# A change to a kernel

A Trainium2 kernel in raw Bass. Each change is traced through the code before it is run; then its result is given, and at the end why.

## The inputs

From the reference program:

~~~python
D_MODEL = 1024
BATCH = 1
SEQ = 512
DEPTH = 2
CHUNK = 64
Q_BLOCK = 128
N_MIXERS = 2
FOX_HEADS = 16
FOX_HEAD_DIM = D_MODEL // FOX_HEADS
HGRN_EXPAND = 128
HGRN_HEADS = D_MODEL // HGRN_EXPAND
HGRN_HEAD_DIM = HGRN_EXPAND
D_FF = -(-8 * D_MODEL // (3 * 256)) * 256
N_FOX = (DEPTH + 1) // 2
N_HGRN = DEPTH // 2
EPS = 1e-6
NORM_EPS = 1e-6
SB_HEADS = 8
SB_HEAD_DIM = 64
SB_WIDTH = SB_HEADS * SB_HEAD_DIM
POOL_WINDOWS = (2, 4, 8, 16)
POOL_GROUPS = len(POOL_WINDOWS)
POOL_WIDTH = D_MODEL - SB_WIDTH
POOL_GROUP_DIM = POOL_WIDTH // POOL_GROUPS
EVEN_IN_WIDTH = 3 * SB_WIDTH + POOL_WIDTH
EVEN_MIX_WIDTH = SB_WIDTH + POOL_WIDTH
GLA_HEADS = 4
GLA_KEY_WIDTH = D_MODEL // 2
GLA_VALUE_WIDTH = D_MODEL
GLA_KEY_DIM = GLA_KEY_WIDTH // GLA_HEADS
GLA_VALUE_DIM = GLA_VALUE_WIDTH // GLA_HEADS
GLA_GATE_RANK = 16
GLA_TAU = 16.0
ODD_IN_WIDTH = 2 * GLA_KEY_WIDTH + 2 * GLA_VALUE_WIDTH + GLA_GATE_RANK
FFN_HIDDEN = 2816
CONV_WIDTH = 3
N_EVEN = (DEPTH + 1) // 2
def setup_inputs(seed=0):
    out = dict(first_inputs(seed))
    for name, value in second_inputs(seed + 1).items():
        if name != "x":
            out[name + "_2"] = value
    return out
def setup_inputs(seed=0):
    import zlib
    import numpy as np
    out = dict(_drawn_inputs(seed))
    spreads = {}
    factors = {'hgrn_gnorm': 4.157,
     'mix_norm_even_2': 6.95,
     'sb_q_gain_2': 8.0,
     'sb_k_gain_2': 8.0,
     'mix_norm_odd_2': 5.328,
     'gla_b_a_2': 32.794,
     'gla_o_gain_2': 24.482,
     'ffn_norm_2': 5.411,
     'ffn_conv_b_2': 8.0}
    for name, (base, spread) in spreads.items():
        noise = np.random.default_rng([zlib.crc32(name.encode()), seed]).standard_normal(out[name].shape)
        drawn = base * np.exp(spread * noise) if base else spread * noise
        out[name] = __import__('jax').numpy.asarray(drawn.astype(out[name].dtype))
    for name, factor in factors.items():
        out[name] = (out[name] * factor).astype(out[name].dtype)
    return out
~~~

## The kernel

This version passes the check below. Parts that the changes do not touch are left out, as marked.

~~~python
from contextlib import ExitStack, contextmanager
import concourse.bass as bass
import numpy as np
from concourse import mybir
F32 = mybir.dt.float32
F32R = mybir.dt.float32r
U32 = mybir.dt.uint32
ACT = mybir.ActivationFunctionType
ALU = mybir.AluOpType
AX_X = mybir.AxisListType.X
P = 128
T = 512
TT = T // P
D = 1024
DT = D // P
FF = 2816
FT = FF // P
# ... lines 18 to 21 left out
EPS = 1e-6
# ... lines 23 to 53 left out
COL, _at = {}, 0
for _name, _n in (
    ("gain", 8 * DT), ("mix_even", DT), ("ffn_norm0", DT), ("mix_odd", DT), ("ffn_norm1", DT),
    ("fox_b", 1), ("lb_table", 3 * DT), ("hgrn_norm", 1), ("sb_q", 1), ("sb_k", 1), ("pool_scale", 4),
    ("gla_b", 4), ("gla_norm", 2), ("onehot", FOX_HEADS), ("conv0", 4 * 2 * FT), ("conv1", 4 * 2 * FT),
):
    COL[_name] = _at
    _at += _n
N_COLS = _at
PRE_GAIN = [COL["gain"], COL["gain"] + 2 * DT, COL["gain"] + 4 * DT, COL["gain"] + 6 * DT,
            COL["mix_even"], COL["ffn_norm0"], COL["mix_odd"], COL["ffn_norm1"]]
POST_GAIN = [COL["gain"] + DT, COL["gain"] + 3 * DT, COL["gain"] + 5 * DT, COL["gain"] + 7 * DT]
# ... lines 66 to 68 left out
def build(nc, io, stop=8):
# ... lines 70 to 75 left out
    with ExitStack() as ctx:
# ... lines 77 to 86 left out
        def sem(name):
            name = SHARED.get(name, (name,))[0]
            if name not in sems:
                sems[name] = ctx.enter_context(nc.semaphore(name))
            return sems[name]
        CREDITED = ("fx_out", "fx_turned", "hg_rstd", "hg_st", "hg_on", "hg_qe", "hg_lv", "hg_ms", "hg_lvl", "hg_scs", "hg_acc",
                    "hg_o", "hg_ds", "hg_sts", "hg_outh", "hg_out")
        def wait(eng, name, value):
            if isinstance(value, int) and value < 1:
                return
            of, base = SHARED.get(name, (name, 0))
            eng.wait_ge(sem(name), value + base + (of in CREDITED))
# ... lines 99 to 113 left out
        cols = fixed("cols", [P, N_COLS])
        ident = fixed("ident", [P, P])
        ones = fixed("ones", [P, P])
# ... lines 117 to 138 left out
        ps = [ctx.enter_context(nc.psum_tensor(f"bank{i}", [P, T], F32)) for i in range(8)]
# ... lines 140 to 144 left out
        mix_hi = nc.alloc_sbuf_tensor_at("mix_hi", [P, DT, T], F32R, offset=mix_at)
        mix_lo = nc.alloc_sbuf_tensor_at("mix_lo", [P, DT, T], F32R, offset=mix_at + 4 * DT * T)
# ... lines 147 to 157 left out
        def convert_dve(dve, slot, u, size):
            dve.wait_ge(sem("hi_ready"), u + 1)
            nc.vector.tensor_tensor(w_lo[:, slot, 0:size], raw[:, slot % 2, 0:size],
                                    w_hi[:, slot, 0:size].bitcast(F32), ALU.subtract).then_inc(sem("split_ready"), 1)
# ... lines 162 to 202 left out
        def act_square(act, q, i, par, src):
            if not isinstance(i, int) or 9 * q + i > 0:
                act.wait_ge(sem("sq_added"), 9 * q + i)
            nc.scalar.activation(sq[:, par, :], src, ACT.Square).then_inc(sem("sq_ready"), 1)
# ... lines 207 to 214 left out
        def pe_sum(pe, q):
            pe.wait_ge(sem("sq_added"), 9 * q + 9)
            nc.tensor.matmul(ps[7][:], ones[:], sq_sum[:], start=True, stop=True).then_inc(sem("ms_ready"), 1)
        def act_rstd(act, q):
            act.wait_ge(sem("ms_ready"), q + 1)
            nc.scalar.activation(ln_ms[:], ps[7][:], ACT.Ln, bias=EPS, scale=1.0 / D).then_inc(sem("ln_ready"), 1)
            act.wait_ge(sem("ln_ready"), q + 1)
            nc.scalar.activation(rstd[:], ln_ms[:], ACT.Exp, scale=-0.5).then_inc(sem("rstd_ready"), 1)
        def norm_dve(dve, s):
            q = PRE_SUM[s]
            dve.wait_ge(sem("rstd_ready"), q + 1)
            for i in range(DT + 1):
                if i < DT:
# ... lines 228 to 230 left out
                    nc.vector.scalar_tensor_tensor(tmp[:, i % 2, :], h[:, i, :], cols[:, g:g + 1], rstd[:], ALU.mult,
                                                   ALU.mult).then_inc(sem("xn_ready"), 1)
                if i:
                    k = i - 1
                    dve.wait_ge(sem("xhi_ready"), DT * s + k + 1)
                    nc.vector.tensor_tensor(x_lo[:, k, :], tmp[:, k % 2, :], x_hi[:, k, :].bitcast(F32),
                                            ALU.subtract).then_inc(sem("x_ready"), 1)
# ... lines 238 to 277 left out
        def end_dve(dve, s):
            if s < 4:
# ... lines 280 to 282 left out
                for i in range(DT + 2):
                    if i < DT:
# ... lines 285 to 287 left out
                        nc.vector.scalar_tensor_tensor(post_t[:, i % 2, :], y[:, i, :], cols[:, g:g + 1], rstd[:],
                                                       ALU.mult, ALU.mult).then_inc(sem("post_ready"), 1)
# ... lines 290 to 319 left out
        def act_ffn(act, s):
            f = s // 2
            def up_body(j, u, last):
                for p in range(2):
# ... lines 324 to 330 left out
                    else:
                        m = FT * (f - 2) + ft
                        cb = COL[f"conv{f - 2}"]
                        act.wait_ge(sem("gated_ready"), n + 2)
                        for half, buf in enumerate((conv_a, conv_g)):
                            used(act, u + 2 * p + half)
                            idx = 2 * ft + half
                            nc.scalar.activation(buf[:], ps[2 * p + half][:], ACT.Identity,
                                                 bias=cols[:, bass.ds(cb + 6 * FT + idx, 1)],
                                                 scale=cols[:, bass.ds(cb + 4 * FT + idx, 1)]).then_inc(sem("tap_ready"), 1)
# ... lines 341 to 354 left out
        def dve_ffn(dve, s):
            f = s // 2
            def up_body(j, u, last):
                for p in range(2):
# ... lines 359 to 361 left out
                    if f >= 2:
                        m = FT * (f - 2) + ft
                        cb = COL[f"conv{f - 2}"]
                        for half, buf in enumerate((conv_a, conv_g)):
                            idx = 2 * ft + half
                            dve.wait_ge(sem("tap_ready"), 2 * m + half + 1)
                            nc.vector.scalar_tensor_tensor(buf[:, 1:T], ps[2 * p + half][:, 0:T - 1],
                                                           cols[:, bass.ds(cb + 2 * FT + idx, 1)], buf[:, 1:T],
                                                           ALU.mult, ALU.add).then_inc(sem("tap1_ready"), 1)
                            dve.wait_ge(sem("tap1_ready"), 2 * m + half + 1)
                            ins = nc.vector.scalar_tensor_tensor(buf[:, 2:T], ps[2 * p + half][:, 0:T - 2],
                                                                 cols[:, bass.ds(cb + idx, 1)], buf[:, 2:T],
                                                                 ALU.mult, ALU.add)
# ... lines 375 to 383 left out
                    nc.vector.tensor_tensor(gated[:, p, :], silu[:, p, :], second, ALU.mult).then_inc(sem("gated_ready"), 1)
                    dve.wait_ge(sem("ahi_ready"), n + 1)
                    nc.vector.tensor_tensor(a_lo[:, ft, :], gated[:, p, :], a_hi[:, ft, :].bitcast(F32),
                                            ALU.subtract).then_inc(sem("a_ready"), 1)
# ... lines 388 to 397 left out
        def pe_out(pe, s, name, ready):
            def body(j, u, last):
                for c in range(4):
                    bank_free(pe, s, 4 * j + c) if (s, j, c) > (0, 0, 1) else None
                    pe.wait_ge(sem("split_ready"), u + c + 1)
                    for k in range(DT):
                        ready(pe, k)
                        ins = mm3(ps[c % 2][:], [w[:, c, k * P:(k + 1) * P] for w in (w_hi, w_lo)],
                                  [mix_hi[:, k, :], mix_lo[:, k, :]], k == 0, k == DT - 1)
# ... lines 407 to 550 left out
        def act_fox(act):
# ... lines 552 to 555 left out
            b = cols[:, COL["fox_b"]:COL["fox_b"] + 1]
            nc.scalar.activation(g_abs, ps[4][:], ACT.Abs, bias=b).then_inc(sem("fx_ls"), 1)
            act.wait_ge(sem("fx_ls"), 1)
            nc.scalar.activation(g_exp, g_abs, ACT.Exp, scale=-1.0).then_inc(sem("fx_ls"), 1)
            act.wait_ge(sem("fx_ls"), 2)
            nc.scalar.activation(g_abs, g_exp, ACT.Ln, bias=1.0).then_inc(sem("fx_ls"), 1)
            u0 = u_of("fox_qk")
            def exps(head, hd):
                for qt, maxed in ((3, 1), (2, 3), (0, 3), (1, 4)):
# ... lines 565 to 568 left out
                    nc.scalar.activation(prob[:, PROB_AT[qt]:PROB_AT[qt] + n], ps[S_BANK[qt]][:, S_AT[qt]:S_AT[qt] + n],
                                         ACT.Exp, bias=neg_max[:, hd, qt:qt + 1],
# ... lines 571 to 575 left out
            def output(head, hd, m):
                act.wait_ge(sem("fx_pv"), head + 1)
                r = ROWS[hd]
                nc.scalar.activation(mix_hi[r, m, :], ps[7][r, :], ACT.Copy).then_inc(sem("fx_outh"), 1)
            def step(p, par, do_proj, do_mix, last):
# ... lines 581 to 588 left out
                if do_proj:
# ... lines 590 to 592 left out
                    for hd in range(2):
                        nc.scalar.activation(q_hi[hd][ROWS[hd], :], ps[0][ROWS[hd], :], ACT.Copy,
                                             scale=0.125).then_inc(sem("fx_qh"), 1)
# ... lines 596 to 608 left out
        def dve_fox(dve):
# ... lines 610 to 614 left out
            nc.vector.tensor_tensor(gate_lo[:], gate_raw[:], gate_hi[:].bitcast(F32), ALU.subtract).then_inc(sem("fx_gate"), 2)
# ... lines 616 to 619 left out
            b = cols[:, COL["fox_b"]:COL["fox_b"] + 1]
# ... lines 621 to 624 left out
            nc.vector.tensor_tensor(log_f[:], c_sum[:], g_abs, ALU.subtract).then_inc(sem("fx_setup"), 1)
            dve.wait_ge(sem("fx_setup"), 2)
            nc.vector.tensor_tensor_scan(c_sum[:], fox_ones[:], log_f[:], 0.0, ALU.mult, ALU.add).then_inc(sem("fx_setup"), 1)
# ... lines 628 to 630 left out
            nc.vector.tensor_tensor(c_left[:], c_sum[:], c_head[:].bitcast(F32), ALU.subtract).then_inc(sem("fx_setup"), 1)
# ... lines 632 to 640 left out
            def forget(head):
                col = COL["onehot"] + head
                nc.vector.tensor_scalar(c_head[:], c_right[:].bitcast(F32), cols[:, bass.ds(col, 1)], None,
                                        ALU.mult).then_inc(sem("fx_c"), 1)
# ... lines 645 to 650 left out
            def normalise(head, hd):
# ... lines 652 to 654 left out
                for qt in range(TT):
                    sl = slice(PROB_AT[qt], PROB_AT[qt] + P * (qt + 1))
                    ins = nc.vector.tensor_scalar(prob[:, sl], prob[:, sl], rsums[:, hd, qt:qt + 1], None, ALU.mult)
                ins.then_inc(sem("fx_prob"), 1)
            def turned(head):
                for n_, (bank, at, n, to) in enumerate(PT_PARTS):
                    dve.wait_ge(sem("fx_pth"), 3 * head + n_ + 1)
                    ins = nc.vector.tensor_tensor(pt_lo[:, to:to + n], ps[bank][:, at:at + n],
                                                  pt_hi[:, to:to + n].bitcast(F32), ALU.subtract)
                ins.then_inc(sem("fx_pt"), 1)
            def output(head, hd, m):
                dve.wait_ge(sem("fx_outh"), head + 1)
                r = ROWS[hd]
                nc.vector.tensor_tensor(mix_lo[r, m, :], ps[7][r, :], mix_hi[r, m, :].bitcast(F32),
                                        ALU.subtract).then_inc(sem("fx_out"), 1)
            def step(p, par, do_proj, do_mix, last):
# ... lines 671 to 678 left out
                if do_proj:
                    for hd in range(2):
                        r = ROWS[hd]
                        dve.wait_ge(sem("fx_qh"), 2 * p + hd + 1)
                        nc.vector.scalar_tensor_tensor(q_lo[hd][r, :], ps[0][r, :], 0.125, q_hi[hd][r, :].bitcast(F32),
                                                       ALU.mult, ALU.subtract)
# ... lines 685 to 691 left out
                if do_proj:
                    dve.wait_ge(sem("fx_kh"), p + 1)
                    nc.vector.tensor_tensor(k_lo[:], ps[1][:], k_hi[:].bitcast(F32), ALU.subtract).then_inc(sem("fx_qk"), 1)
# ... lines 695 to 700 left out
        def pool_fox(pool):
            pool.wait_ge(sem("tokens_out"), 16)
            def stage(m, first):
# ... lines 704 to 707 left out
                nc.gpsimd.tensor_tensor(vs_lo[:], fv[:, m, :, :], vs_hi[:].bitcast(F32),
                                        ALU.subtract).then_inc(sem("fx_vs"), 1)
# ... lines 710 to 723 left out
        def stage(pool, v, vs, m, tag, used_name, used_per):
# ... lines 725 to 727 left out
            nc.gpsimd.tensor_tensor(vs[1][:], v[:, m, :, :], vs[0][:].bitcast(F32),
                                    ALU.subtract).then_inc(sem(tag + "_vs"), 1)
# ... lines 730 to 738 left out
        hgate = hg_g[:].rearrange("p (m t) -> p m t", m=8)
# ... lines 740 to 757 left out
        ho, hr = (hg.take(n, [P, T])[:] for n in ("ho", "hr"))
# ... lines 759 to 770 left out
            step(9, 1, False, False, True, True, True)
            step(10, 0, False, False, False, True, True)
        def less_middle(ve, out, l):
            if l == 3:
                v = lambda t: t.rearrange("p (g x) -> p g x", x=8)
                return ve.tensor_tensor(v(out), v(hb[:]), v(hb[:])[:, :, 3:4].to_broadcast([P, T // 8, 8]), ALU.subtract)
            b_, d_, half = halves(hb[:], l), halves(out, l), 32 >> l
            ref = b_[:, :, 0, half - 1:half].to_broadcast([P, T // (2 * half), half])
            ve.tensor_tensor(d_[:, :, 1, :], b_[:, :, 1, :], ref, ALU.subtract)
            return ve.tensor_tensor(d_[:, :, 0, :], ref, b_[:, :, 0, :], ALU.subtract)
        def pe_turn_kd(pe, bank, src):
            for tt in range(TT):
                ins = nc.tensor.transpose(ps[bank][:, tt * P:(tt + 1) * P], src[:, tt * P:(tt + 1) * P], ident[:])
            return ins
        def pe_hgrn(pe):
            pe_tokens(pe, 2, "hgrn_v", 16)
            pe.wait_ge(sem("tokens_out"), 32)
            pe_gates(pe, 2, "hgrn_g", 0)
            pe.wait_ge(sem("gates_out"), 8)
            u0 = u_of("hgrn_qf")
            def level(m, l):
                wait(pe, "hg_lvl", 4 * m + l + 1)
                wait(pe, "hg_acc", 4 * m + l - 1)
                key, query = (lx[0], lx[1]) if l == 3 else (lx[l % 2], lx[l % 2])
                for tt in range(TT):
                    sl = slice(tt * P, (tt + 1) * P)
                    ins = mm3(ps[2 + l % 2][:, sl], [x[:, sl] for x in key], [x[:, sl] for x in query], True, True)
                ins.then_inc(sem("hg_lv"), 1)
            def step(p, par, do_proj, do_levels, do_out, do_norm, last):
                m, b, c = p - 1, p - 2, p - 3
                if do_proj:
                    wait(pe, "hg_q", p)
                    pe_unit(pe, 2, 2 * par, u0 + 2 * p, 0)
                if do_out:
# ... lines 805 to 815 stand in the diff
                if do_levels:
                    level(m, 0)
                    level(m, 1)
                    level(m, 2)
                if do_out:
                    wait(pe, "hg_scs", b + 1)
                    wait(pe, "hg_qes", b + 1)
                    wait(pe, "hg_sts", b + 1)
                    wait(pe, "hg_on", b)
                    for tt in range(TT):
                        mm3(ps[7][:, tt * P:(tt + 1) * P], [x[:, tt, :] for x in hvs], [x[:, tt * P:(tt + 1) * P] for x in scs],
                            True, False)
                        for c in (2 * tt, 2 * tt + 1):
                            if c:
                                sl = slice(c * CHUNK, (c + 1) * CHUNK)
                                ins = mm3(ps[7][:, sl], [x[:, c, :] for x in sts], [x[:, sl] for x in qe], False, c == 2 * tt + 1)
# ... lines 832 to 844 stand in the diff
        def act_hgrn(act):
            act.wait_ge(sem("hg_lb"), 1)
            nc.scalar.activation(lbt[:, 1:4, :], lbt[:, 1:4, :], ACT.Exp).then_inc(sem("hg_lbe"), 1)
            act_tokens(act, "hgrn_v", lambda cb, tt: hv[:, 2 * cb:2 * cb + 2, tt, :], 16)
            act_gates(act, "hgrn_g", hgate)
            u0 = u_of("hgrn_qf")
            def step(p, par, do_proj, do_levels, do_out, do_norm, last):
                m, b, c = p - 1, p - 2, p - 3
                ex = lambda out, src, name, **k: nc.scalar.activation(out, src, ACT.Exp, **k).then_inc(sem(name), 1)
                cp = lambda out, src, name: nc.scalar.activation(out, src, ACT.Copy).then_inc(sem(name), 1)
                c0 = lambda: ahead(convert_act, act, "hgrn_qf", 2 * par, u0 + 2 * p, last) if do_proj else None
                c1 = lambda: ahead(convert_act, act, "hgrn_qf", 2 * par + 1, u0 + 2 * p + 1, last) if do_proj else None
                def kd_hi(half):
                    wait(act, "hg_kdt", b + 1)
                    wait(act, "hg_ds", b)
                    cp(kd[0][ROWS[half], half, :, :], ps[4][ROWS[half], :].rearrange("p (t c) -> p t c", t=TT), "hg_kdh")
                def level_hi(n, l, to, src):
                    wait(act, "hg_pr", 5 * m + n + 1)
                    wait(act, "hg_lv", 4 * m + l)
                    cp(to[0][:], src, "hg_prh")
                if do_levels:
                    used(act, u0 + 2 * m)
                    wait(act, "hg_qe", m)
                    cp(hq[:], ps[0][:], "hg_q")
# ... lines 869 to 874 stand in the diff
                    wait(act, "hg_sig", 3 * m + 1)
                    nc.scalar.activation(sg0, sg1, ACT.Ln, bias=1.0).then_inc(sem("hg_sig"), 1)
                if do_out:
                    kd_hi(1)
# ... lines 879 to 894 stand in the diff
                    cp(scs[0][:], sc[:], "hg_sch")
                c0()
                if do_levels:
                    wait(act, "hg_d0", m + 1)
                    ex(dl[0], dl[0], "hg_e")
                    wait(act, "hg_d", 4 * m + 1)
# ... lines 901 to 909 stand in the diff
                if do_out:
# ... lines 911 to 916 stand in the diff
                    ex(sg0, dl[1], "hg_e3", scale=-1.0)
                    wait(act, "hg_e3", m + 1)
                    ex(dl[1], dl[1], "hg_e")
                    level_hi(2, 1, lx[0], pr[0])
# ... lines 921 to 936 stand in the diff
                    cp(qe[0][:], pr[1], "hg_qeh")
            steps4(act, step)
            act_out(act, 2, "hgrn_out")
        def dve_hgrn(dve):
            lt = COL["lb_table"]
            row = lambda r: cols[:, lt + r * DT:lt + (r + 1) * DT]
            dve.wait_ge(sem("x_ready"), 8 * 2 + 8)
            n = [0]
            def link(ins, name="hg_setup"):
                n[0] += 1
                ins.then_inc(sem(name), 1)
                dve.wait_ge(sem(name), n[0])
            link(nc.vector.tensor_tensor(lbt[:, 0, :], row(0), row(1), ALU.max))
            link(nc.vector.tensor_tensor(lbt[:, 0, :], lbt[:, 0, :], row(2), ALU.max))
            for r in range(3):
                ins = nc.vector.tensor_tensor(lbt[:, 1 + r, :], row(r), lbt[:, 0, :], ALU.subtract)
            ins.then_inc(sem("hg_lb"), 1)
            for t in kd:
                nc.vector.memset(t[ROWS[1], 0, :, :].bitcast(F32), 0.0)
                nc.vector.memset(t[ROWS[0], 1, :, :].bitcast(F32), 0.0)
            link(nc.vector.memset(sc[:], 0.0))
            dve.wait_ge(sem("hg_lbe"), 1)
            link(nc.vector.tensor_tensor(lbt[:, 6, :], lbt[:, 1, :], lbt[:, 2, :], ALU.add))
            link(nc.vector.tensor_tensor(lbt[:, 4, :], lbt[:, 6, :], lbt[:, 3, :], ALU.add))
            link(nc.vector.reciprocal(lbt[:, 5, :], lbt[:, 4, :]))
            link(nc.vector.tensor_tensor(lbt[:, 6, :], lbt[:, 6, :], lbt[:, 5, :], ALU.mult))
            link(nc.vector.tensor_scalar(lbt[:, 7, :], lbt[:, 6, :], -1.0, 1.0, ALU.mult, ALU.add))
            dve_ahead_only(dve, "hgrn_v")
            dve_ahead_only(dve, "hgrn_g")
            dve.wait_ge(sem("hg_consts"), 32)
            u0 = u_of("hgrn_qf")
            def step(p, par, do_proj, do_levels, do_out, do_norm, last):
                m, b, c = p - 1, p - 2, p - 3
                tt_ = lambda out, a, c, op, name: nc.vector.tensor_tensor(out, a, c, op).then_inc(sem(name), 1)
                c0 = lambda: ahead(convert_dve, dve, "hgrn_qf", 2 * par, u0 + 2 * p, last) if do_proj else None
                c1 = lambda: ahead(convert_dve, dve, "hgrn_qf", 2 * par + 1, u0 + 2 * p + 1, last) if do_proj else None
                def take(head, l):
                    nc.vector.copy_predicated(sc[:].rearrange("p (t c) -> p t c", t=TT),
                                              lv_mask[:, l:l + 1, :].to_broadcast([P, TT, P]),
                                              ps[2 + l % 2][:].rearrange("p (t c) -> p t c", t=TT)).then_inc(sem("hg_acc"), 1)
                def product(l):
                    wait(dve, "hg_e", 4 * m + l + 1)
                    out, e_ = halves(pr[l % 2], l), halves(dl[l % 2], l)
                    nc.vector.tensor_tensor(out[:, :, 1, :], halves(hq[:], l)[:, :, 1, :], e_[:, :, 1, :], ALU.mult)
                    tt_(out[:, :, 0, :], halves(hk[:], l)[:, :, 0, :], e_[:, :, 0, :], ALU.mult, "hg_pr")
                def level_lo(n, to, src, name="hg_lvl"):
                    wait(dve, "hg_prh", 5 * m + n + 1)
                    ins = nc.vector.tensor_tensor(to[1][:], src, to[0][:].bitcast(F32), ALU.subtract)
                    ins.then_inc(sem(name), 1)
                def f_and_k():
                    wait(dve, "hg_sig", 3 * m + 3)
                    wait(dve, "hg_kd", m)
                    lb = [lbt[:, r, bass.ds(m, 1)] for r in (6, 7)]
                    nc.vector.tensor_scalar(dl[0], sg1, lb[1], lb[0], ALU.mult, ALU.add).then_inc(sem("hg_f"), 1)
                    wait(dve, "hg_f", m + 1)
                    nc.vector.tensor_scalar(hk[:], dl[0], -1.0, 1.0, ALU.mult, ALU.add).then_inc(sem("hg_k"), 1)
                if do_levels:
                    used(dve, u0 + 2 * m + 1)
                    wait(dve, "hg_pr", 5 * m)
                    nc.vector.tensor_scalar(sg0, ps[1][:], -80.0, None, ALU.max).then_inc(sem("hg_fl"), 1)
                if do_out:
                    wait(dve, "hg_lv", 4 * b + 4)
                    wait(dve, "hg_ds", b)
                    wait(dve, "hg_acc", 4 * b + 3)
                    for half in range(2):
                        wait(dve, "hg_kdh", 2 * b + half + 1)
                        r = ROWS[half]
                        ins = nc.vector.tensor_tensor(kd[1][r, half, :, :], ps[4][r, :].rearrange("p (t c) -> p t c", t=TT),
                                                      kd[0][r, half, :, :].bitcast(F32), ALU.subtract)
                        if half == 0:
                            take(b, 3)
                    ins.then_inc(sem("hg_kds"), 1)
                if do_levels:
                    f_and_k()
                if do_out:
                    wait(dve, "hg_qeh", b + 1)
                    wait(dve, "hg_o", b)
                    tt_(qe[1][:], pr[1], qe[0][:].bitcast(F32), ALU.subtract, "hg_qes")
                if do_levels:
                    wait(dve, "hg_lf", m + 1)
                    nc.vector.tensor_scalar(sg1, sg0, LOG_F_MIN, None, ALU.max).then_inc(sem("hg_lfc"), 1)
                    wait(dve, "hg_lfc", m + 1)
                    wait(dve, "hg_eb", m)
                    wait(dve, "hg_d", 4 * m)
                    nc.vector.tensor_tensor_scan(hb[:], scan_mask[:], sg1, 0.0, ALU.mult, ALU.add).then_inc(sem("hg_b"), 1)
# ... lines 1022 to 1038 stand in the diff
                    wait(dve, "hg_lv", 4 * m)
                    level_lo(0, lx[0], pr[0])
                if do_out:
                    wait(dve, "hg_sch", b + 1)
# ... lines 1043 to 1051 stand in the diff
                    wait(dve, "hg_sts", b)
                    for c in range(1, NCH):
                        ds_ = ps[5 + (c - 1) // 4][:, ((c - 1) % 4) * P:((c - 1) % 4 + 1) * P]
                        if c == 1:
                            nc.vector.tensor_copy(st[:, 1, :], ds_).then_inc(sem("hg_st"), 1)
                        else:
                            wait(dve, "hg_st", 7 * b + c - 1)
                            nc.vector.scalar_tensor_tensor(st[:, c, :], st[:, c - 1, :], dec[:, c - 1:c], ds_, ALU.mult,
                                                           ALU.add).then_inc(sem("hg_st"), 1)
                if do_levels:
                    wait(dve, "hg_lvl", 4 * m + 1)
                    product(2)
                c0()
# ... lines 1065 to 1070 stand in the diff
                    level_lo(2, lx[0], pr[0])
                    take(m, 0)
                    wait(dve, "hg_e", 4 * m + 4)
                    wait(dve, "hg_lvl", 4 * m + 2)
                    tt_(pr[1], hq[:], dl[1], ALU.mult, "hg_pr")
# ... lines 1076 to 1087 stand in the diff
                    v = lambda t: t.rearrange("p (g x) -> p g x", x=CHUNK)
                    wait(dve, "hg_ed", m + 1)
                    wait(dve, "hg_lvl", 4 * m + 4)
                    tt_(pr[0], hk[:], dl[0], ALU.mult, "hg_kd")
                    wait(dve, "hg_eb", m + 1)
                    wait(dve, "hg_lq", m + 1)
                    tt_(pr[1], hq[:], sg1, ALU.mult, "hg_qe")
                    take(m, 2)
                    wait(dve, "hg_st", 7 * m)
                    nc.vector.tensor_copy(dec[:], v(sg1)[:, :, CHUNK - 1]).then_inc(sem("hg_dec"), 1)
            steps4(dve, step)
            dve_out(dve, 2, "hgrn_out")
        def pool_hgrn(pool):
            pool.wait_ge(sem("x_ready"), 8 * 2 + 1)
            nc.gpsimd.dma_start(lv_mask[:], io["lv_mask"]).then_inc(sem("hg_consts"), 16)
            nc.gpsimd.dma_start(scan_mask[:], io["scan_mask"]).then_inc(sem("hg_consts"), 16)
            pool.wait_ge(sem("tokens_out"), 32)
            def head(m):
                wait(pool, "hg_b", m + 1)
                wait(pool, "hg_pr", 5 * m)
                less_middle(nc.gpsimd, dl[1], 1).then_inc(sem("hg_d"), 1)
                wait(pool, "hg_pr", 5 * m + 1)
                less_middle(nc.gpsimd, dl[0], 2).then_inc(sem("hg_d"), 1)
                wait(pool, "hg_pr", 5 * m + 2)
                less_middle(nc.gpsimd, dl[1], 3).then_inc(sem("hg_d"), 1)
                wait(pool, "hg_pr", 5 * m + 3)
                v = lambda t: t.rearrange("p (g x) -> p g x", x=CHUNK)
                last_b = v(hb[:])[:, :, CHUNK - 1:CHUNK].to_broadcast([P, NCH, CHUNK])
                nc.gpsimd.tensor_tensor(v(dl[0]), last_b, v(hb[:]), ALU.subtract).then_inc(sem("hg_d"), 1)
                stage(pool, hv, hvs, m, "hg", "hg_o", 1)
# ... lines 1118 to 1133 left out
        s_ones = sb.take("ones", [P, T])
# ... lines 1135 to 1202 left out
        def act_sb(act):
# ... lines 1204 to 1208 left out
            for i in range(4):
                wait(act, "sb_mixed", i + 1)
                c = COL["pool_scale"] + i
                nc.scalar.activation(B[i % 2], ps[4 + i][:], ACT.Copy, scale=cols[:, c:c + 1]).then_inc(sem("sb_pscaled"), 1)
                wait(act, "sb_pscaled", i + 1)
                wait(act, "sb_pool_out", i)
                nc.scalar.activation(mix_hi[:, 4 + i, :], B[i % 2], ACT.Copy).then_inc(sem("sb_phi"), 1)
            u0 = u_of("sb_qk")
            def rstd_of(bank, n, out):
                wait(act, "sb_ms", n)
                nc.scalar.activation(out, ps[bank][:], ACT.Ln, bias=EPS, scale=1.0 / SB_DIM).then_inc(sem("sb_ln"), 1)
                wait(act, "sb_ln", n)
                nc.scalar.activation(out, out, ACT.Exp, scale=-0.5).then_inc(sem("sb_rstd"), 1)
            def front(head):
# ... lines 1223 to 1230 left out
                nc.scalar.activation(s_prob[:], s_abs[:], ACT.Exp, scale=-1.0).then_inc(sem("sb_e"), 1)
                wait(act, "sb_e", head + 1)
                nc.scalar.activation(s_abs[:], s_prob[:], ACT.Ln, bias=1.0).then_inc(sem("sb_l"), 1)
# ... lines 1234 to 1241 left out
            def output(head, hd, m):
                wait(act, "sb_pv", head + 1)
                r = ROWS[hd]
                nc.scalar.activation(mix_hi[r, m, :], ps[7][r, :], ACT.Copy).then_inc(sem("sb_outh"), 1)
            def step(p, par, do_proj, do_mix, last):
# ... lines 1247 to 1254 left out
                if do_proj:
                    for n, (raw_, bank) in enumerate(((qraw, 0), (kraw, 1))):
# ... lines 1257 to 1259 left out
                        nc.scalar.activation(B[n], ps[bank][:], ACT.Square).then_inc(sem("sb_square"), 1)
# ... lines 1261 to 1264 left out
                if do_proj:
# ... lines 1266 to 1270 left out
                    for hd in range(2):
                        nc.scalar.activation(sq_hi[hd][ROWS[hd], :], qraw[ROWS[hd], :], ACT.Copy, scale=0.125).then_inc(sem("sb_qh"), 1)
# ... lines 1273 to 1279 left out
        def dve_sb(dve):
# ... lines 1281 to 1290 left out
            for i in range(4):
# ... lines 1292 to 1305 left out
                nc.vector.tensor_tensor(dst[:, 0:16], src[:, 0:16], p_inv[:, i, :], ALU.mult)
                nc.vector.tensor_scalar(dst[:, 16:T], src[:, 16:T], 1.0 / width, None, ALU.mult).then_inc(sem("sb_window"), 1)
                k += 1
                wait(dve, "sb_window", k)
                nc.vector.tensor_tensor(px[:, i, :], dst, px[:, i, :], ALU.subtract).then_inc(sem("sb_pooled"), 1)
            for i in range(4):
                wait(dve, "sb_phi", i + 1)
                nc.vector.tensor_tensor(mix_lo[:, 4 + i, :], B[i % 2], mix_hi[:, 4 + i, :].bitcast(F32),
                                        ALU.subtract).then_inc(sem("sb_pool_out"), 1)
            u0 = u_of("sb_qk")
            def remaining(head):
# ... lines 1317 to 1322 left out
                for qt in range(TT):
# ... lines 1324 to 1327 left out
                    nc.vector.tensor_tensor_scan(rev, s_ones[:, 0:n], rev, 0.0, ALU.mult, ALU.add).then_inc(sem("sb_cum"), 1)
                for qt in range(TT):
# ... lines 1330 to 1333 left out
                    nc.vector.tensor_tensor(s_abs[:, sl], z, s_sum[:, sl], ALU.subtract).then_inc(sem("sb_left"), 1)
            def turned(head):
                for n_, (bank, at, n, to) in enumerate(PT_PARTS):
                    wait(dve, "sb_pth", 3 * head + n_ + 1)
                    ins = nc.vector.tensor_tensor(spt_lo[:, to:to + n], ps[bank][:, at:at + n],
                                                  spt_hi[:, to:to + n].bitcast(F32), ALU.subtract)
                ins.then_inc(sem("sb_pt"), 1)
            def output(head, hd, m):
                wait(dve, "sb_outh", head + 1)
                r = ROWS[hd]
                nc.vector.tensor_tensor(mix_lo[r, m, :], ps[7][r, :], mix_hi[r, m, :].bitcast(F32),
                                        ALU.subtract).then_inc(sem("sb_out"), 1)
            def step(p, par, do_proj, do_mix, last):
# ... lines 1347 to 1355 left out
                if do_proj:
                    wait(dve, "sb_rstd", 2 * p + 1)
                    nc.vector.scalar_tensor_tensor(qraw[:], qraw[:], cols[:, COL["sb_q"]:COL["sb_q"] + 1], B[3], ALU.mult,
                                                   ALU.mult).then_inc(sem("sb_qkn"), 1)
                    wait(dve, "sb_rstd", 2 * p + 2)
                    nc.vector.scalar_tensor_tensor(kraw[:], kraw[:], cols[:, COL["sb_k"]:COL["sb_k"] + 1], B[4], ALU.mult,
                                                   ALU.mult).then_inc(sem("sb_qkn"), 1)
                    wait(dve, "sb_qkn", 2 * p + 2)
                    for hd in range(2):
                        r = ROWS[hd]
                        wait(dve, "sb_qh", 2 * p + hd + 1)
                        nc.vector.scalar_tensor_tensor(sq_lo[hd][r, :], qraw[r, :], 0.125, sq_hi[hd][r, :].bitcast(F32),
                                                       ALU.mult, ALU.subtract)
                    wait(dve, "sb_kh", p + 1)
                    nc.vector.tensor_tensor(sk_lo[:], kraw[:], sk_hi[:].bitcast(F32), ALU.subtract).then_inc(sem("sb_qk"), 1)
# ... lines 1371 to 1402 left out
        def pe_gla(pe):
# ... lines 1404 to 1419 left out
            def step(p, par, do_proj, do_mix, last):
# ... lines 1421 to 1439 left out
                if do_mix:
# ... lines 1441 to 1450 left out
                    nc.tensor.matmul(ps[3][:], ones[:], B[2], start=True, stop=True).then_inc(sem("gla_ms"), 1)
            steps(pe, 4, step)
            pe_out(pe, 6, "gla_out", lambda e, k: wait(e, "gla_out", k + 1))
        def act_gla(act):
# ... lines 1455 to 1459 left out
            for i in range(4):
                wait(act, "gla_logit", i + 1)
                c = COL["gla_b"] + i
                nc.scalar.activation(g_ls[:, i, :], ps[4 + i][:], ACT.Abs, bias=cols[:, c:c + 1]).then_inc(sem("gla_abs"), 1)
            wait(act, "gla_abs", 4)
            nc.scalar.activation(g_ls[:], g_ls[:], ACT.Exp, scale=-1.0).then_inc(sem("gla_exp"), 1)
            wait(act, "gla_exp", 1)
            nc.scalar.activation(g_ls[:], g_ls[:], ACT.Ln, bias=1.0).then_inc(sem("gla_ln"), 1)
            act_gates(act, "gla_r", ggate)
            u0 = u_of("gla_qk")
            def step(p, par, do_proj, do_mix, last):
# ... lines 1471 to 1474 left out
                if do_mix:
# ... lines 1476 to 1487 left out
                    for vt in range(2):
                        nc.scalar.activation(B[vt + 2], ps[7 if vt == 0 else 2][:], ACT.Square).then_inc(sem("gla_sq"), 1)
                    wait(act, "gla_ms", m + 1)
                    nc.scalar.activation(B[3], ps[3][:], ACT.Ln, bias=EPS, scale=1.0 / 256).then_inc(sem("gla_rstd"), 1)
                    wait(act, "gla_rstd", 2 * m + 1)
                    nc.scalar.activation(B[4], B[3], ACT.Exp, scale=-0.5).then_inc(sem("gla_rstd"), 1)
                    for vt in range(2):
                        wait(act, "gla_og", 2 * m + vt + 1)
                        nc.scalar.activation(mix_hi[:, 2 * m + vt, :], B[2 + vt], ACT.Copy).then_inc(sem("gla_outh"), 1)
                if do_proj:
                    used(act, u0 + 2 * p)
                    wait(act, "gla_qs", p)
                    nc.scalar.activation(gq[:], ps[0][:], ACT.Copy, scale=float(P) ** -0.5).then_inc(sem("gla_q"), 1)
                    wait(act, "gla_diff", p + 1)
                    nc.scalar.activation(B[0], B[1], ACT.Exp, scale=1.0 / GLA_TAU).then_inc(sem("gla_decay"), 1)
                    nc.scalar.activation(gdec[:], gcum[:, bass.ds(p, 1), :].rearrange("p a (g x) -> p (a g) x", x=CHUNK)[:, :, CHUNK - 1],
                                         ACT.Exp, scale=1.0 / GLA_TAU).then_inc(sem("gla_dec"), 1)
            steps(act, 4, step)
            act_out(act, 6, "gla_out")
        def dve_gla(dve):
# ... lines 1508 to 1512 left out
            nc.vector.tensor_tensor(g_lo[:], g_raw[:], g_hi[:].bitcast(F32), ALU.subtract).then_inc(sem("gla_gate"), 1)
            dve_ahead_only(dve, "gla_v")
            for i in range(4):
                wait(dve, "gla_abs", i + 1)
                c = COL["gla_b"] + i
                nc.vector.tensor_scalar(gcum[:, i, :], ps[4 + i][:], cols[:, c:c + 1], 0.0, ALU.add, ALU.min).then_inc(sem("gla_min"), 1)
            wait(dve, "gla_min", 4)
            wait(dve, "gla_ln", 1)
            for i in range(4):
                nc.vector.tensor_tensor(g_ls[:, i, :], gcum[:, i, :], g_ls[:, i, :], ALU.subtract).then_inc(sem("gla_la"), 1)
            for i in range(4):
                wait(dve, "gla_la", i + 1)
                nc.vector.tensor_tensor_scan(gcum[:, i, :], g_scan[:], g_ls[:, i, :], 0.0, ALU.mult, ALU.add).then_inc(sem("gla_cum"), 1)
# ... lines 1526 to 1528 left out
            def step(p, par, do_proj, do_mix, last):
# ... lines 1530 to 1533 left out
                if do_mix:
                    for half in range(2):
                        wait(dve, "gla_kdh", 2 * m + half + 1)
                        r = ROWS[half]
                        ins = nc.vector.tensor_tensor(gkd[1][r, half, :, :], ps[2][r, :].rearrange("p (t c) -> p t c", t=TT),
                                                      gkd[0][r, half, :, :].bitcast(F32), ALU.subtract)
                    ins.then_inc(sem("gla_kds"), 1)
                    wait(dve, "gla_qh", m + 1)
                    nc.vector.tensor_tensor(gqs[1][:], gq[:], gqs[0][:].bitcast(F32), ALU.subtract).then_inc(sem("gla_qs"), 1)
                    wait(dve, "gla_dec", m + 1)
                    for c in range(NCH):
# ... lines 1545 to 1548 left out
                        else:
                            wait(dve, "gla_st", 8 * m + c)
                            nc.vector.scalar_tensor_tensor(gst[:, c, :], gst[:, c - 1, :], gdec[:, c:c + 1], ds_, ALU.mult,
                                                           ALU.add).then_inc(sem("gla_st"), 1)
                    for half in range(2):
                        wait(dve, "gla_sth", 2 * m + half + 1)
                        sl = slice(4 * half, 4 * half + 4)
                        nc.vector.tensor_tensor(gsts[1][:, sl, :], gst[:, sl, :], gsts[0][:, sl, :].bitcast(F32),
                                                ALU.subtract).then_inc(sem("gla_sts"), 1)
# ... lines 1558 to 1560 left out
                    for vt in range(2):
                        g = COL["gla_norm"] + vt
                        nc.vector.scalar_tensor_tensor(B[2 + vt], ps[7 if vt == 0 else 2][:], cols[:, g:g + 1], B[4], ALU.mult,
                                                       ALU.mult).then_inc(sem("gla_on"), 1)
                    for vt in range(2):
                        wait(dve, "gla_on", 2 * m + vt + 1)
                        nc.vector.tensor_tensor(B[2 + vt], B[2 + vt], ggate[:, 2 * m + vt, :], ALU.mult).then_inc(sem("gla_og"), 1)
                    for vt in range(2):
                        wait(dve, "gla_outh", 2 * m + vt + 1)
                        nc.vector.tensor_tensor(mix_lo[:, 2 * m + vt, :], B[2 + vt], mix_hi[:, 2 * m + vt, :].bitcast(F32),
                                                ALU.subtract).then_inc(sem("gla_out"), 1)
                if do_proj:
# ... lines 1573 to 1575 left out
                    nc.vector.tensor_tensor(v(B[1]), cum[:, :, CHUNK - 1:CHUNK].to_broadcast([P, NCH, CHUNK]), cum,
                                            ALU.subtract).then_inc(sem("gla_diff"), 1)
                    wait(dve, "gla_decay", p + 1)
                    used(dve, u0 + 2 * p + 1)
                    nc.vector.tensor_tensor(B[1], ps[1][:], B[0], ALU.mult).then_inc(sem("gla_kd"), 1)
# ... lines 1581 to 1594 left out
        def _(sp):
            sp.dma_start(cols[:], io["cols"]).then_inc(sem("consts_loaded"), 16)
            sp.dma_start(ident[:], io["ident"]).then_inc(sem("consts_loaded"), 16)
            sp.dma_start(ones[:], io["ones"]).then_inc(sem("consts_loaded"), 16)
# ... lines 1599 to 1679 left out
def _cols(i):
    f = lambda a: a.reshape(-1, P).T
    c = np.zeros((P, N_COLS), np.float32)
    def put(name, a):
        c[:, COL[name]:COL[name] + a.shape[1]] = a
# ... lines 1685 to 1689 left out
    for a in range(0, P, 32):
        c[a:a + FOX_HEADS, COL["fox_b"]] = i["fox_b_f"][0]
        c[a:a + FOX_HEADS, COL["onehot"]:COL["onehot"] + FOX_HEADS] = np.eye(FOX_HEADS)
    put("lb_table", f(i["hgrn_lb_table"]))
    put("hgrn_norm", f(i["hgrn_gnorm"]))
# ... lines 1695 to 1703 left out
def layout(i):
# ... lines 1705 to 1707 left out
    a = {
        "x": i["x"][0].T.reshape(DT, P, T),
        "cols": _cols(i),
        "ident": np.eye(P, dtype=np.float32),
        "ones": np.ones((P, P), np.float32),
        "negmask": np.where(np.arange(P)[:, None] >= np.arange(P)[None, :], 0.0, NEG).astype(np.float32),
        "negmask_strict": np.where(np.arange(P)[:, None] > np.arange(P)[None, :], 0.0, NEG).astype(np.float32),
        "block_ones": np.kron(np.eye(2), np.ones((64, 64))).astype(np.float32),
# ... lines 1716 to 1756 left out
~~~

## The check

Each version is built for the chip and then run in the instruction-level simulator with its race detector on. The run must end, and the outputs must be finite and agree with the reference within bounds. A version can fail by a data race, a semaphore race, a deadlock, NaN or inf, wrong values, a read of memory that it has not written, or a refusal by the build. The simulator fills memory that was never written with NaN and refuses most reads of bytes that still belong to an earlier tile.

## Change 1, to the kernel above

~~~diff
--- before.py
+++ after.py
@@ -805,11 +805,13 @@
                     wait(pe, "hg_kds", b + 1)
                     wait(pe, "hg_vs", b + 1)
                     wait(pe, "hg_st", 7 * b)
-                    wait(pe, "hg_rstd", 2 * b - 1)
                     for c in range(NCH - 1):
                         out = ps[5 + c // 4][:, (c % 4) * P:(c % 4 + 1) * P]
                         ins = mm3(out, [x[:, c % 2, c // 2, :] for x in kd], [x[:, c // 2, :] for x in hvs], True, True)
                     ins.then_inc(sem("hg_ds"), 1)
+                if do_norm:
+                    wait(pe, "hg_sq", c + 1)
+                    nc.tensor.matmul(ps[4][:], ones[:], ho, start=True, stop=True).then_inc(sem("hg_ms"), 1)
                 if do_proj:
                     wait(pe, "hg_fl", p)
                     pe_unit(pe, 2, 2 * par + 1, u0 + 2 * p + 1, 1)
@@ -832,13 +834,10 @@
                     ins.then_inc(sem("hg_o"), 1)
                 if do_levels:
                     level(m, 3)
-                if do_out:
-                    wait(pe, "hg_sq", b + 1)
-                    wait(pe, "hg_st", 7 * b + 7)
-                    nc.tensor.matmul(ps[6][:], ones[:], ho, start=True, stop=True).then_inc(sem("hg_ms"), 1)
                 if do_levels:
                     wait(pe, "hg_kd", m + 1)
                     wait(pe, "hg_kds", m)
+                    wait(pe, "hg_rstd", 2 * b - 1)
                     pe_turn_kd(pe, 4, pr[0]).then_inc(sem("hg_kdt"), 1)
             steps4(pe, step)
             pe_out(pe, 2, "hgrn_out", lambda e, k: wait(e, "hg_out", k + 1))
@@ -869,6 +868,11 @@
                     wait(act, "hg_fl", m + 1)
                     wait(act, "hg_dec", m)
                     ex(sg1, sg0, "hg_sig", scale=-1.0)
+                if do_norm:
+                    wait(act, "hg_o", c + 1)
+                    wait(act, "hg_outh", c)
+                    wait(act, "hg_out", c)
+                    nc.scalar.activation(ho, ps[7][:], ACT.Square).then_inc(sem("hg_sq"), 1)
                 if do_out:
                     kd_hi(0)
                 if do_levels:
@@ -879,16 +883,9 @@
                 if do_levels:
                     wait(act, "hg_sig", 3 * m + 2)
                     ex(sg1, sg0, "hg_sig", scale=-1.0)
-                if do_norm:
-                    wait(act, "hg_ms", c + 1)
-                    wait(act, "hg_on", c)
-                    nc.scalar.activation(hr, ps[6][:], ACT.Ln, bias=EPS, scale=1.0 / P).then_inc(sem("hg_rstd"), 1)
                 if do_levels:
                     wait(act, "hg_f", m + 1)
                     nc.scalar.activation(sg0, dl[0], ACT.Ln).then_inc(sem("hg_lf"), 1)
-                if do_norm:
-                    wait(act, "hg_rstd", 2 * c + 1)
-                    ex(hr, hr, "hg_rstd", scale=-0.5)
                 if do_out:
                     wait(act, "hg_acc", 4 * b + 4)
                     wait(act, "hg_o", b)
@@ -901,9 +898,6 @@
                     ex(dl[1], dl[1], "hg_e")
                     level_hi(0, 0, lx[0], pr[0])
                     level_hi(1, 0, lx[1], pr[1])
-                if do_norm:
-                    wait(act, "hg_og", c + 1)
-                    cp(mix_hi[:, c, :], ho, "hg_outh")
                 if do_levels:
                     wait(act, "hg_d", 4 * m + 2)
                     ex(dl[0], dl[0], "hg_e")
@@ -911,6 +905,13 @@
                     wait(act, "hg_st", 7 * b + 7)
                     wait(act, "hg_o", b)
                     cp(sts[0][:, 1:NCH, :], st[:, 1:NCH, :], "hg_sth")
+                if do_norm:
+                    wait(act, "hg_ms", c + 1)
+                    wait(act, "hg_on", c)
+                    nc.scalar.activation(hr, ps[4][:], ACT.Ln, bias=EPS, scale=1.0 / P).then_inc(sem("hg_rstd"), 1)
+                if do_norm:
+                    wait(act, "hg_rstd", 2 * c + 1)
+                    ex(hr, hr, "hg_rstd", scale=-0.5)
                 if do_levels:
                     wait(act, "hg_d", 4 * m + 3)
                     wait(act, "hg_lfc", m + 1)
@@ -921,16 +922,15 @@
                     wait(act, "hg_b", m + 1)
                     ex(sg1, hb[:], "hg_eb")
                     level_hi(3, 2, lx[1], pr[1])
+                if do_norm:
+                    wait(act, "hg_og", c + 1)
+                    cp(mix_hi[:, c, :], ho, "hg_outh")
+                if do_levels:
                     wait(act, "hg_d", 4 * m + 4)
                     ex(dl[0], dl[0], "hg_ed")
                 c1()
                 if do_levels:
                     level_hi(4, 3, lx[0], pr[0])
-                if do_out:
-                    wait(act, "hg_o", b + 1)
-                    wait(act, "hg_outh", b)
-                    wait(act, "hg_out", b)
-                    nc.scalar.activation(ho, ps[7][:], ACT.Square).then_inc(sem("hg_sq"), 1)
                 if do_levels:
                     wait(act, "hg_qe", m + 1)
                     wait(act, "hg_o", m)
@@ -1022,17 +1022,10 @@
                     wait(dve, "hg_b", m + 1)
                     wait(dve, "hg_k", m + 1)
                     less_middle(nc.vector, dl[0], 0).then_inc(sem("hg_d0"), 1)
-                if do_norm:
-                    wait(dve, "hg_rstd", 2 * c + 2)
-                    g = COL["hgrn_norm"]
-                    nc.vector.scalar_tensor_tensor(ho, ps[7][:], cols[:, g:g + 1], hr, ALU.mult, ALU.mult).then_inc(sem("hg_on"), 1)
                 if do_levels:
                     wait(dve, "hg_q", m + 1)
                     wait(dve, "hg_kdt", m)
                     product(0)
-                if do_norm:
-                    wait(dve, "hg_on", c + 1)
-                    tt_(ho, ho, hgate[:, c, :], ALU.mult, "hg_og")
                 if do_levels:
                     wait(dve, "hg_qes", m)
                     product(1)
@@ -1043,9 +1036,6 @@
                     tt_(scs[1][:], sc[:], scs[0][:].bitcast(F32), ALU.subtract, "hg_scs")
                 if do_levels:
                     level_lo(1, lx[1], pr[1])
-                if do_norm:
-                    wait(dve, "hg_outh", c + 1)
-                    tt_(mix_lo[:, c, :], ho, mix_hi[:, c, :].bitcast(F32), ALU.subtract, "hg_out")
                 if do_out:
                     wait(dve, "hg_ds", b + 1)
                     wait(dve, "hg_dec", b + 1)
@@ -1065,6 +1055,10 @@
                 if do_out:
                     wait(dve, "hg_sth", b + 1)
                     tt_(sts[1][:, 1:NCH, :], st[:, 1:NCH, :], sts[0][:, 1:NCH, :].bitcast(F32), ALU.subtract, "hg_sts")
+                if do_norm:
+                    wait(dve, "hg_rstd", 2 * c + 2)
+                    g = COL["hgrn_norm"]
+                    nc.vector.scalar_tensor_tensor(ho, ps[7][:], cols[:, g:g + 1], hr, ALU.mult, ALU.mult).then_inc(sem("hg_on"), 1)
                 if do_levels:
                     wait(dve, "hg_lv", 4 * m + 1)
                     wait(dve, "hg_scs", m)
@@ -1076,12 +1070,19 @@
                     wait(dve, "hg_e3", m + 1)
                     wait(dve, "hg_lvl", 4 * m + 3)
                     tt_(pr[0], hk[:], sg0, ALU.mult, "hg_pr")
+                if do_norm:
+                    wait(dve, "hg_on", c + 1)
+                    tt_(ho, ho, hgate[:, c, :], ALU.mult, "hg_og")
                 c1()
                 if do_levels:
                     wait(dve, "hg_lv", 4 * m + 2)
                     wait(dve, "hg_acc", 4 * m + 1)
                     level_lo(3, lx[1], pr[1], "hg_lq")
                     take(m, 1)
+                if do_norm:
+                    wait(dve, "hg_outh", c + 1)
+                    tt_(mix_lo[:, c, :], ho, mix_hi[:, c, :].bitcast(F32), ALU.subtract, "hg_out")
+                if do_levels:
                     wait(dve, "hg_lv", 4 * m + 3)
                     wait(dve, "hg_acc", 4 * m + 2)
                     level_lo(4, lx[0], pr[0])
~~~

### Trace

1. The hunks in order.
- PE, first hunk: drops the `hg_rstd` wait ahead of the ds matmuls into banks 5 and 6. A `do_norm` block is added after them, with a wait on `hg_sq` at `c + 1` and a matmul of `ones` by `ho` into bank 4.
- PE, second hunk: drops the old sum into bank 6 with its waits on `hg_sq` and `hg_st`. The `hg_rstd` wait at `2 * b - 1` now stands before `pe_turn_kd` into bank 4.
- ACT: the Square of bank 7 into `ho` moves from the end of step b to the start of step c, one trip later. Ln now reads bank 4, and Ln and Exp on `hr` come after the `hg_sth` copy. The copy into `mix_hi[:, c, :]` moves later.
- DVE: the `hg_on`, `hg_og` and `hg_out` instructions move later, past the state loop. They index `hgate`, `mix_lo` and `mix_hi` by `c`.

2. Trip ranges. `m, b, c = p - 1, p - 2, p - 3`. D is 1024 with heads of 128, so there are 8 heads. The printed tail is `step(9, 1, False, False, True, True, True)` and `step(10, 0, False, False, False, True, True)`; the flags are do_proj, do_levels, do_out, do_norm, last. Out work therefore runs for b = 0..7 at p = 2..9, and norm work for c = 0..7 at p = 3..10. Both flags hold on p = 3..9. The first lines of the step driver are left out, but 8 norms ending at p = 10 give this range.

3. Bank 4 between norm and turn. In step p, `kd_hi` on ACT and the `kd[1]` subtract on DVE read bank 4 for head b. PE waits `hg_kds` at b + 1 before the ds matmuls, and the norm matmul follows on the same queue. `hg_kds` is raised by the last of the two subtracts, and each subtract waits on `hg_kdh` from its own ACT copy. So the readers are finished when the matmul begins. At p = 10 there is no do_out, but step 9 has already waited for `hg_kds` 8. This overwrite is ordered.

4. Bank 4 after the norm. Ln is the first of the two `hg_rstd` increments for head c, bringing the count to 2c + 1. `pe_turn_kd` in step p waits for 2b - 1 = 2(c + 1) - 1 = 2c + 1. At p = 3 that is 1, and at p = 2 it is -1, which `wait` skips for an integer. The moved wait orders the Ln read before the transpose.

5. Banks 5 and 6. Bank 6 no longer carries the sum, so the removed `hg_rstd` wait protected a read that has gone. DVE reads of the ds values are covered by `wait(pe, "hg_st", 7 * b)`. That removal closes.

6. `ho` and bank 7. Square in step p waits `hg_o` at c + 1, then `hg_outh` and `hg_out` at c, the readers of the previous `ho`. PE rewrites bank 7 for head b only after `hg_on` at b = c + 1, which DVE raises once it has read bank 7. `hg_on` waits on `hg_rstd` 2c + 2, which follows `hg_ms` and so `hg_sq`. The dependency is sound if every `c` is really p - 3.

7. Is `c` really p - 3 at each moved line? On PE the added block stands after `for c in range(NCH - 1):`. That is a plain `for` in the body of `step`, so it rebinds the same Python local. NCH is T / CHUNK = 512 / 64 = 8, so the loop runs c = 0..6 and leaves c = 6. No line between `ins.then_inc(sem("hg_ds"), 1)` and the new `wait(pe, "hg_sq", c + 1)` restores it.

8. Values of that wait. At p = 2 do_norm is false and nothing is asked. At p = 3 the intended threshold is 1, but the emitted one is 7. At p = 6 it is 7 where 4 is meant. At p = 9 it is 7, right by coincidence. At p = 10 the loop does not run, c is 7 and the threshold is 8, which is right. If the middle trips are a device loop, 6 is still a build-time integer and the first trip still asks for 7.

9. Can `hg_sq` reach 7 while PE stands at p = 3? The only printed increment is the ACT Square, one per norm step. At p = 3 it waits `hg_o` 1, raised by PE in step 2, and brings the count to 1. The next Square belongs to p = 4. Before it, ACT in step 3 meets `wait(act, "hg_ms", c + 1)`, which is 1 because the ACT step never rebinds `c`. Apart from the `CREDITED` one, which `wait` also adds to the threshold, `hg_ms` is raised only by the matmul behind PE's wait. `hg_sq` is not in `CREDITED`, and any shared base is added to the threshold, so it offers no slack. PE waits for ACT and ACT waits for PE. ACT may stop even earlier, at a wait on `hg_lv` or `hg_acc` that needs later PE work in the same step. The hang is certain on every schedule.

10. DVE has the same defect. `for c in range(1, NCH):` leaves c = 7, and the moved norm block comes after it. At p = 3 it would emit `wait(dve, "hg_rstd", 16)`, then `hg_on` 8 and `hg_outh` 8, and index `hgate[:, 7, :]` and `mix_lo[:, 7, :]`. In the old order these lines stood ahead of the loop. With PE mended, this would hang too: `hg_rstd` is 2 after head 0, and bank 7 is not released until `hg_on` rises. The parameter `c` of the lambda `tt_` is its own name and harms nothing.

11. Does anything fail earlier? Through p = 2 no norm instruction runs. The other moves leave the heads' level work as it was. At p = 3 Square reads bank 7 after `hg_o` 1, with no PE write pending, and no other printed line touches `ho` by then. The operands are legal: a matmul of fp32 `ones` by `ho` into PSUM, and Ln reading a PSUM bank. The bank 4 output is 512 fp32 columns, exactly one bank. No race or refusal is seen before the stop.

12. Weighing. The intended schedule of semaphores and banks holds, but the loop variable overwrites the head index on both PE and DVE. The first fault met is PE's wait for `hg_sq` 7 in step 3, when the count can only be 1. The forecast is a deadlock in the mixer's fourth step.

Verdict before the run: it deadlocks (chance of passing: 2 in 100).

### Result

The version deadlocked.

~~~text
DeadlockException: Deadlock detected!
simulate(): machine quiescent with 12 timeline(s) still parked — deadlock:
  Core 0: ACT waits for PE, PE waits for ACT.
  The program has branches, so an instruction said to be still to come may never run.
  Core 0: ACT is stuck at I-10647 (EventSemaphore, just before kernel.py:911): hg_ms (Sem123) is 1 and must be >= 2. PE I-3986 (Matmult, kernel.py:814) would add 1, but PE is stuck at it; 5 more instructions would add to it.
  Core 0: PE is stuck at I-3986 (Matmult, kernel.py:814): hg_sq (Sem157) is 1 and must be >= 7. ACT I-10576 (Activation, kernel.py:875) adds 1 on each pass of its loop, and ACT is stuck in that loop at I-10647; 5 more instructions would add to it.
  Core 0: SP is stuck at I-16170 (FusedRegOps, just before kernel.py:1613): split_ready (Sem112) is 117 and must be >= 118. DVE I-13739 (TensorTensor, kernel.py:160) adds 1 on each pass of its loop, and DVE is stuck in that loop at I-13743; 115 more instructions would add to it.
  Core 0: PL is stuck at I-16011 (TensorCopy, kernel.py:726): hg_o (Sem127) is 2 and must be >= 3. PE I-4111 (Matmult, kernel.py:179) would add 1, but comes 103 instructions after I-3
~~~

## Trying a fix

Step 9 found it: PE holds at `hg_sq` 1 against 7, from the leftover `c` of the ds loop. ACT's `hg_ms` threshold of 2 is `c + 1` plus the `CREDITED` one. Step 10's DVE loop needs the same renaming. PE's later `for c in (2 * tt, 2 * tt + 1):` has no reader after it.

~~~diff
--- before.py
+++ after.py
@@ -806,7 +806,7 @@
                     wait(pe, "hg_vs", b + 1)
                     wait(pe, "hg_st", 7 * b)
-                    for c in range(NCH - 1):
-                        out = ps[5 + c // 4][:, (c % 4) * P:(c % 4 + 1) * P]
-                        ins = mm3(out, [x[:, c % 2, c // 2, :] for x in kd], [x[:, c // 2, :] for x in hvs], True, True)
+                    for ch in range(NCH - 1):
+                        out = ps[5 + ch // 4][:, (ch % 4) * P:(ch % 4 + 1) * P]
+                        ins = mm3(out, [x[:, ch % 2, ch // 2, :] for x in kd], [x[:, ch // 2, :] for x in hvs], True, True)
                     ins.then_inc(sem("hg_ds"), 1)
                 if do_norm:
@@ -1041,11 +1041,11 @@
                     wait(dve, "hg_dec", b + 1)
                     wait(dve, "hg_sts", b)
-                    for c in range(1, NCH):
-                        ds_ = ps[5 + (c - 1) // 4][:, ((c - 1) % 4) * P:((c - 1) % 4 + 1) * P]
-                        if c == 1:
+                    for ch in range(1, NCH):
+                        ds_ = ps[5 + (ch - 1) // 4][:, ((ch - 1) % 4) * P:((ch - 1) % 4 + 1) * P]
+                        if ch == 1:
                             nc.vector.tensor_copy(st[:, 1, :], ds_).then_inc(sem("hg_st"), 1)
                         else:
-                            wait(dve, "hg_st", 7 * b + c - 1)
-                            nc.vector.scalar_tensor_tensor(st[:, c, :], st[:, c - 1, :], dec[:, c - 1:c], ds_, ALU.mult,
+                            wait(dve, "hg_st", 7 * b + ch - 1)
+                            nc.vector.scalar_tensor_tensor(st[:, ch, :], st[:, ch - 1, :], dec[:, ch - 1:ch], ds_, ALU.mult,
                                                            ALU.add).then_inc(sem("hg_st"), 1)
                 if do_levels:
~~~

Every moved norm line then uses `p - 3`: PE asks `hg_sq` 1 in step 3, and DVE asks `hg_rstd` 2 before the credit. Bank 4 is held by `hg_rstd` before each turn; in step 10, with no turn between, Square's waits on `hg_outh` and `hg_out` put the Ln of head 6 before the last sum. The remaining risk is an ordering fault hidden in later steps or in left-out lines, since no run has passed step 3; none shows in the printed order. Chance of passing: 88 in 100.

The patched version passed the check.

The pass confirms that the norm lines no longer take a leftover index and that no fault shows in the later steps or in the left-out lines; the patched version was not run on a chip. The patch cures the fault and gives up no part of the change and no overlap: it only renames loop variables. Naming the head apart from `c` would do as well. The DVE renaming was not tested alone.

## Why change 1 failed

A plain Python `for` in the body of `step` rebinds the name for every line that follows it in the same call. The rule is Python scoping, read from the code.

Before the change, PE's norm wait used `b`, which no loop rebinds, and DVE's norm lines stood ahead of its `for c in range(1, NCH):`. ACT's `step` has no such loop.

A chip would hang too, since the emitted waits themselves cannot be met.

The trace in hindsight. The forecast of the trace was right. Steps 7 to 9 decided it.

Step 9 is false where it says that ACT may stop earlier at a wait on `hg_lv` or `hg_acc` "that needs later PE work in the same step". Ahead of the `hg_ms` wait at p = 3, those waits ask 8 and 8 before the credit. The four levels of each of the first two heads supply them, and PE issued those levels by the end of step 2. The message shows ACT at `hg_ms`. Step 9 also gives that wait as "which is 1": this is the argument, and the credit makes it 2.

Step 10 is false at "`hg_rstd` is 2 after head 0": `hg_rstd` is in `CREDITED`, so it would be 3, against an emitted 17 for `wait(dve, "hg_rstd", 16)`. Step 4 leaves out the same credit in "bringing the count to 2c + 1": the count is 2c + 2 and the emitted threshold is also one higher, so its ordering stands. That the credit is raised at all rests on left-out lines; the `hg_ms` count of 1 with no sum yet done supports it.

The hang on DVE was never run by itself; the patched version lacks that fault. NCH = 8 rested on a left-out line, and the reported 7 supports it. The patched version's pass also bears out the ordering of bank 4.

To carry over. When a block is added or moved past a plain Python `for` in the same function, check whether the loop variable rebinds a name that the block uses in wait thresholds or indices, and compute the value the loop leaves behind.
